# A change to a kernel

A Trainium2 kernel in raw Bass. Each change is traced through the code before it is run; then its result is given, and at the end why.

## The inputs

From the reference program:

~~~python
D_MODEL = 1024
BATCH = 1
SEQ = 256
DEPTH = 1
DEC_BATCH = 8
DEC_SEQ = 1
PAST_LEN = 1024
PAGE_SIZE = 128
SSM_EXPAND = 2
D_INNER = SSM_EXPAND * D_MODEL
SSM_HEAD_DIM = 64
SSM_HEADS = D_INNER // SSM_HEAD_DIM
SSM_GROUPS = 4
SSM_HEADS_PER_GROUP = SSM_HEADS // SSM_GROUPS
D_STATE = 128
CONV_WIDTH = 4
CONV_DIM = D_INNER + 2 * SSM_GROUPS * D_STATE
SSD_CHUNK = 128
ATTN_HEAD_DIM = 64
HEADS_PER_DIL_GROUP = 4
DIL_GROUPS = ((128, 1), (512, 4), (2048, 16))
N_ATTN_HEADS = HEADS_PER_DIL_GROUP * len(DIL_GROUPS)
ATTN_WIDTH = N_ATTN_HEADS * ATTN_HEAD_DIM
ATTN_OUT_WIDTH = HEADS_PER_DIL_GROUP * ATTN_HEAD_DIM
PROJ_SIZES = (D_INNER, CONV_DIM, SSM_HEADS, ATTN_WIDTH, ATTN_WIDTH, ATTN_WIDTH, D_MODEL, D_MODEL)
D_IN_PROJ = D_INNER + CONV_DIM + SSM_HEADS + 3 * ATTN_WIDTH + 2 * D_MODEL
N_EXPERTS = 32
TOP_K = 4
D_FF = D_MODEL
SWIGLU_LIMIT = 7.0
SWIGLU_ALPHA = 1.702
MOE_BLOCK = 128
ALPHA = (2.0 * DEPTH) ** 0.25
BETA = (8.0 * DEPTH) ** -0.25
~~~

The reference program's inputs, by name, type and shape:

~~~text
x_prompt: float32 [1, 256, 1024]
x_sample: float32 [8, 1, 1024]
state_ssm: float32 [1, 8, 32, 64, 128]
state_conv: float32 [1, 8, 3, 3072]
cache_kv_w128: float32 [1, 8, 128, 2, 4, 64]
cache_kv_w512: float32 [1, 8, 512, 2, 4, 64]
cache_kv_w2048: float32 [1, 8, 2048, 2, 4, 64]
w_in: float32 [1, 1024, 9504]
conv_w: float32 [1, 4, 3072]
conv_b: float32 [1, 3072]
dt_bias: float32 [1, 32]
a_log: float32 [1, 32]
d_skip: float32 [1, 32]
ssm_norm_g: float32 [1, 2048]
w_out_ssm: float32 [1, 2048, 1024]
w_out_attn: float32 [1, 256, 1024]
w_out: float32 [1, 1024, 1024]
ln1_g: float32 [1, 1024]
ln1_b: float32 [1, 1024]
w_router: float32 [1, 1024, 32]
b_router: float32 [1, 32]
w_gate_up: float32 [1, 32, 1024, 2048]
b_gate_up: float32 [1, 32, 2048]
w_down: float32 [1, 32, 1024, 1024]
b_down: float32 [1, 32, 1024]
ln2_g: float32 [1, 1024]
ln2_b: float32 [1, 1024]
~~~

## The kernel

This version passes the check below. Parts that the changes do not touch are left out, as marked.

~~~python
from contextlib import ExitStack
import numpy as np
import concourse.bass as bass
from concourse import mybir
F32 = mybir.dt.float32
F32R = mybir.dt.float32r
I32 = mybir.dt.int32
U32 = mybir.dt.uint32
ALU = mybir.AluOpType
ACT = mybir.ActivationFunctionType
X = mybir.AxisListType.X
P = 128
D = 1024
KT = D // P
TP, TS = 256, 8
T = TP + TS
INNER, HEADS, HP, NST, GROUPS = 2048, 32, 64, 128, 4
HPG = HEADS // GROUPS
CONV_DIM, CW = 3072, 4
CHUNK = 128
ZT, XT, QT, GT = 16, 24, 18, 16
# ... lines 22 to 26 left out
NH, DH, HG = 12, 64, 4
DIL = ((128, 1), (512, 4), (2048, 16))
PAST = 1024
SCALE = DH ** -0.5
# ... lines 31 to 35 left out
LIMIT, SW_ALPHA = 7.0, 1.702
# ... lines 37 to 40 left out
RING = 5
HL = 4
N_PROJ = 37
# ... lines 44 to 47 left out
SLOTS = 12
NQ, QW = 4, 32
def bc(ap, shape):
    return ap.broadcast_to(shape)
def build(nc, x_prompt, x_sample, state_ssm, state_conv, cache_kv_w128, cache_kv_w512, cache_kv_w2048, w_in,
          conv_w, conv_b, dt_bias, a_log, d_skip, ssm_norm_g, w_out_ssm, w_out_attn, w_out, ln1_g, ln1_b,
          w_router, b_router, w_gate_up, b_gate_up, w_down, b_down, ln2_g, ln2_b,
          y_prompt, y_sample, prompt_ssm, prompt_conv, prompt_kv0, prompt_kv1, prompt_kv2,
          sample_ssm, sample_conv, sample_kv0, sample_kv1, sample_kv2):
# ... lines 57 to 63 stand in the diff
        if name not in sems:
            sems[name] = keep.enter_context(nc.semaphore(name))
        return sems[name]
# ... lines 67 to 69 left out
        def then(self, ins):
            self.n = self.n + 1
            ins.then_inc(self.sem, 1)
            self.eng.wait_ge(self.sem, self.n)
    with keep:
        def sb(stack, name, shape, dt=F32):
            return stack.enter_context(nc.sbuf_tensor(name, shape, dt))
# ... lines 77 to 83 stand in the diff
            "pe_stage": ("params_psum", "dt_raw", "dt_psum", "qkvs_psum", "sturn_psum", "pj_psum", "so_psum",
                          "logits_psum", "rank_psum", "gmT_psum"),
        }
        def stage(name):
            return S(next(s for s, names in STAGES.items() if name in names))
        def reached(name):
            s, names = next((s, names) for s, names in STAGES.items() if name in names)
            return S(s), names.index(name) + 1
        ident = sb(keep, "ident", [P, P])
        ones = sb(keep, "ones", [P, P])
# ... lines 94 to 100 left out
        wlow = sb(keep, "wlow", [P, RING, CH], F32R)
        with ExitStack() as high_ring:
            wh = sb(high_ring, "wh", [P, HL, KT * P], F32R)
# ... lines 104 to 110 stand in the diff
                if words:
                    sb(spot, name + "_gap", [P, words])
                return sb(spot, name, shape, dt)
        SM, XB = 0, 912
        QK = XB + XT * T
        ZA = QK + QT * T
        SA = ZA + ZT * T
        XX = SA + 7680
        HA = XX + 2 * KT * T
# ... lines 120 to 126 left out
        xbc = place(XB, "xbc", [P, XT, T])
# ... lines 128 to 135 left out
        tail = place(QK, "tail", [11, XT, P])
        cs = place(QK + 12 * T, "cs", [P, XT, 32])
        rows = place(SA, "rows", [29, CONV_DIM])
# ... lines 139 to 146 stand in the diff
        btok = place(SA + 5120, "btok", [P, 2, P])
        cbm = place(SA + 5376, "cbm", [P, 2, P])
        ctile = place(SA + 5632, "ctile", [P, HPG, P])
# ... lines 150 to 161 left out
        bias = place(XB + 4224, "bias", [P, 2, 3 * P])
        rel = place(XB + 4992, "rel", [P, 3 * P])
        ast = place(XB + 5376, "ast", [P, 8, 2, NH])
        pT = place(XB + 5568, "pT", [P, 2, 3 * P])
# ... lines 166 to 182 stand in the diff
        xres = sb(moe, "xres", [P, 3, D])
# ... lines 184 to 247 left out
        a_scratch = nc.dram_tensor("a_scratch", (HEADS, TP), F32, kind="Internal").ap()
        def moe_slot(m):
            at = m % SLOTS
# ... lines 251 to 262 left out
        @block.sync
# ... lines 264 to 272 stand in the diff
                if n - RING < N_PROJ:
                    sp.wait_ge(S("tile_done"), 2 * (n - RING) + 2)
                else:
                    sp.wait_ge(S("native_used"), i - RING + 1)
                dst = wraw[:, n % RING, :]
# ... lines 278 to 281 left out
                elif i == N_SSM:
                    load(n, dst.rearrange("p (a c) -> p a c", a=2), w_out_attn[0].rearrange("(a p) c -> p a c", p=P))
                else:
                    r = 256 * (i - N_SSM - N_ATT)
                    load(n, dst.rearrange("p (a c) -> p a c", a=2), w_out[0, r:r + 256, :].rearrange("(a p) c -> p a c", p=P))
            for n in range(N_PROJ, N_PROJ + RING):
                native(n)
            sp.wait_ge(S("kvtok_ready"), 2)
            sp.wait_ge(S("qkvs_ready"), 2)
            for gi, (w, _) in enumerate(DIL):
                for kv in range(2):
# ... lines 293 to 296 left out
                    else:
                        sp.dma_start(prompt_kv[gi][0, 0, w - TP:w, kv].rearrange("(t p) h e -> p t (h e)", p=P),
                                     kvtok[:, :, f:f + 2, :].rearrange("p t f c -> p t (f c)")).then_inc(S("kv_out"), 16)
                    sp.dma_start(sample_kv[gi][0, :, w - 1, kv].rearrange("b h e -> b (h e)"),
# ... lines 301 to 306 stand in the diff
            def down(m, e, j):
                sp.dma_start(moe_slot(m).rearrange("p (a n) -> p a n", a=2),
                             wdn[bass.ds(e, 1), j * 256:(j + 1) * 256, :].rearrange("e (a p) n -> p (e a) n", p=P)).then_inc(
                    S(f"moe_in{m % SLOTS}"), 16)
            sp.wait_ge(S("oT_ready"), 3)
            sp.wait_ge(S("kv_out"), 16 * 12)
            for m in range(KT):
                gate_up(m, 0, m)
            for m in range(8, 20):
                if m == 8:
                    sp.wait_ge(S("branch_b"), KT // 2)
                elif m < SLOTS:
                    sp.wait_ge(S("native_used"), N_SSM + m - 8)
                else:
                    sp.wait_ge(S("chunk_used"), m - SLOTS + 1)
# ... lines 322 to 348 left out
        def _(pool):
# ... lines 350 to 354 left out
            g.memset(ident[:, :], 0.0).then_inc(S("pool_z"), 1)
            pool.wait_ge(S("pool_z"), 2)
            g.affine_select(out=ident[:, :], in_=ident[:, :], compare_op=ALU.not_equal, fill=1.0, base=0,
                            pattern=[[-1, P]], channel_multiplier=1).then_inc(S("ident_ready"), 1)
# ... lines 359 to 368 left out
            g.affine_select(out=later[:, :], in_=later[:, :], compare_op=ALU.is_ge, fill=0.0, base=0,
# ... lines 370 to 395 stand in the diff
                pool.wait_ge(S(f"hs_in{b % HSN}"), 16 * (b // HSN + 1))
                h = hs[:, b % HSN, :, :]
                own.then(g.tensor_tensor(h, h, bc(feat[:, :, 8 + b:9 + b], [P, ZT, P]), ALU.mult))
                pool.wait_ge(S("bx_ready"), b + 1)
                g.tensor_tensor(h, h, sprod[:, b % 2, :, :], ALU.add).then_inc(S("hnew_ready"), 1)
            def c_tile(gi):
                pool.wait_ge(S("cexp_done"), gi + 1)
                ct = xbc[:, C0 + gi, P:2 * P].unsqueeze(1)
                g.tensor_tensor(ctile[:, :, :], ctile[:, :, :], bc(ct, [P, HPG, P]), ALU.mult).then_inc(
                    S("ctile_ready"), 1)
            for it in range(2 * GROUPS):
# ... lines 407 to 439 stand in the diff
            g.iota(ecol[:, :], [[1, NE]], base=0, channel_multiplier=0,
                   allow_small_or_imprecise_dtypes=True).then_inc(S("ecol_ready"), 1)
# ... lines 442 to 444 left out
            g.iota(tabf[0:1, 0:MAX_BLK + 5], [[1, MAX_BLK + 5]], base=0, channel_multiplier=0,
                   allow_small_or_imprecise_dtypes=True).then_inc(S("ecol_ready"), 1)
            pool.wait_ge(S("pool_z"), 3)
            pool.wait_ge(*reached("table_ready"))
# ... lines 449 to 451 left out
            def row_in_block(n, e):
                g.tensor_tensor(sl[:, :], slot[:, :, bass.ds(e, 1)].rearrange("p t e -> p (t e)"),
                                bc(blkbase[:, 0:1], [P, 3]), ALU.subtract).then_inc(S("sl_ready"), 1)
# ... lines 455 to 466 left out
            with pool.Fori(1, nblk) as b:
# ... lines 468 to 470 left out
                columns(e)
# ... lines 472 to 478 stand in the diff
            own = Chain(act, "act_chain")
# ... lines 480 to 482 left out
            for k in range(KT):
                act.wait_ge(S("xT_psum"), k + 1)
                a.activation(xh[:, k, :], bank[k][:, 0:T], ACT.Copy).then_inc(S("xh_done"), 1)
                a.activation(xT[:, k, :], bank[k][:, 0:T], ACT.Copy).then_inc(S("xT_done"), 1)
            def high(m):
                raw_ready(act, m // 2)
                if m >= HL:
                    act.wait_ge(S("tile_done"), m - HL + 1)
                a.activation(high_of(m), half_of(wraw, m), ACT.Copy).then_inc(S("high_done"), 1)
            for m in range(HL):
                high(m)
            act.wait_ge(*reached("params_psum"))
            for i in range(2):
                a.activation(cs[:, 12 * i:12 * i + 12, 0:29], bank[i][:, 0:12 * 32].rearrange(
                    "p (f c) -> p f c", c=32)[:, :, 0:29], ACT.Copy).then_inc(S("params_ready"), 1)
            a.activation(bgu[:, :, :], bank[2].rearrange("p (f e) -> p f e", e=NE), ACT.Copy).then_inc(
                S("params_ready"), 1)
            a.activation(gn[:, :], bank[3][:, 0:ZT], ACT.Copy).then_inc(S("params_ready"), 1)
            act.wait_ge(*reached("dt_abs"))
            own.then(a.activation(dts[:, 1, :], dts[:, 1, :], ACT.Exp))
            a.activation(dts[:, 1, :], dts[:, 1, :], ACT.Ln, bias=1.0).then_inc(S("dt_ln"), 1)
            act.wait_ge(S("cols_in"), 48)
            a.activation(hcol[:, 2:3], hcol[:, 1:2], ACT.Exp).then_inc(S("dt_ln"), 1)
            def slot(m):
                act.wait_ge(S("tile_done"), m + 1)
                out = bank[6 + m % 2][:, 0:T]
# ... lines 509 to 519 stand in the diff
                elif m < G_AT:
                    a.activation(qkv[:, m - Q_AT, :], out, ACT.Copy).then_inc(S("bank_free"), 1)
                else:
                    a.activation(gates[:, m - G_AT, :], out, ACT.Sigmoid).then_inc(S("bank_free"), 1)
                if m + HL < NT:
                    high(m + HL)
            def conv_sigmoid(u):
# ... lines 527 to 533 stand in the diff
                if b >= HSN:
# ... lines 535 to 540 left out
            def decay_in(it):
# ... lines 542 to 544 left out
                src = a_scratch[gi * HPG:(gi + 1) * HPG, c * P:(c + 1) * P].unsqueeze(0).broadcast_to([P, HPG, P])
                act.dma_start(acb[:, it % 3, :, :], src).then_inc(S(f"acb_in{it % 3}"), 16)
# ... lines 547 to 556 left out
            for u in range(XT // 2):
                slot(2 * u)
                slot(2 * u + 1)
                if u == 0:
                    act.wait_ge(*reached("acum_ready"))
                    a.activation(dts[:, 4, 0:TP], dts[:, 4, 0:TP], ACT.Exp, scale=-1.0).then_inc(S("dt_exp"), 1)
                    a.activation(hcol[:, 4:5], acum[:, 1, P - 1:P], ACT.Exp).then_inc(S("dt_exp"), 1)
                    a.activation(dts[:, 7, 8:16], dts[:, 3, TP:T], ACT.Exp).then_inc(S("dt_exp"), 1)
                    act.dma_start(a_scratch, acum[:, :, :].rearrange("h c l -> h (c l)")).then_inc(S("a_out"), 16)
                if u == 2:
                    act.wait_ge(*reached("dt_psum"))
                    a.activation(dtok[:, :, :], bank[0][:, 0:6 * HEADS].rearrange("p (a h) -> p a h", a=6),
                                 ACT.Copy).then_inc(S("dtok_ready"), 1)
                    a.activation(feat[:, :, :], bank[1][:, 0:ZT * 17].rearrange("p (a h) -> p a h", a=ZT),
                                 ACT.Copy).then_inc(S("dtok_ready"), 1)
                    a.activation(dec1[:, :], bank[2][:, 0:HEADS], ACT.Copy).then_inc(S("dtok_ready"), 1)
                    act.wait_ge(S("a_out"), 16)
                    for it in range(3):
# ... lines 575 to 585 stand in the diff
            act.wait_ge(S("tail_ready"), 3)
# ... lines 587 to 591 left out
            def ssd_prepare(it):
# ... lines 593 to 596 left out
                a.activation(btok[:, it % 2, :], bank[1][:, 0:P], ACT.Copy).then_inc(S("btok_ready"), 1)
# ... lines 598 to 677 left out
            act.wait_ge(S("yz_ready"), GROUPS)
            for t in range(2):
                act.wait_ge(S("kv_psum"), t + 1)
                a.activation(kvtok[:, t, :, :], psum[:, 3 * t:3 * t + 3, :].rearrange("p b (f c) -> p (b f) c", c=P),
                             ACT.Copy).then_inc(S("kvtok_ready"), 1)
            slot(66)
            slot(67)
            act.wait_ge(*reached("qkvs_psum"))
            act.wait_ge(S("pssm_out"), 16 * GROUPS)
            a.activation(qkvs[:, 0:16, :], psum[0:TS, 0:4, :].rearrange("p b (f c) -> p (b f) c", c=P),
# ... lines 688 to 695 stand in the diff
                w, d = DIL[gi]
                n = min(P, PAST // d)
                v = caches[gi][0].rearrange("b (j d) t h e -> j b d t (h e)", d=d)
# ... lines 699 to 716 stand in the diff
                             accum_out=ast[:, 2, 0, h:h + 1])
                a.activation(pa[:, h, P:3 * P], pa[:, h, P:3 * P], ACT.Exp, bias=ast[:, 1, 1, h:h + 1],
                             accum_out=ast[:, 2, 1, h:h + 1]).then_inc(S("aexp_done"), 1)
            act.wait_ge(S("aexp_done"), NH)
# ... lines 721 to 730 stand in the diff
                a.activation(pT[:, n % 2, :], bank[n % 2][:, 0:3 * P], ACT.Copy).then_inc(S("pT_ready"), 1)
            act.wait_ge(*reached("sarg_ready"))
            a.activation(ss[:, :, :], ss[:, :, :], ACT.Exp).then_inc(stage("sexp_done"), 1)
            act.wait_ge(*reached("ssum_ready"))
            a.activation(sst[:, 3, :], sst[:, 2, :], ACT.Ln).then_inc(stage("sln_done"), 1)
# ... lines 736 to 748 stand in the diff
            act.dma_start(xres[0:TS, 2, :], x_sample.rearrange("b s d -> (b s) d")).then_inc(S("xres_in"), 16)
            act.dma_start(lnp[:, 0, :], ln1_g.broadcast_to([P, D])).then_inc(S("xres_in"), 16)
            act.dma_start(lnp[:, 1, :], ln1_b.broadcast_to([P, D])).then_inc(S("xres_in"), 16)
            act.dma_start(wr[:, :, :], w_router[0].rearrange("(k p) e -> p k e", p=P)).then_inc(S("router_in"), 16)
            act.dma_start(br[:, :], b_router.broadcast_to([P, NE])).then_inc(S("router_in"), 16)
            act.dma_start(bdn[:, :], b_down[0]).then_inc(S("router_in"), 16)
            def deviation(t, nth):
                r = P if t < 2 else TS
                act.wait_ge(S("var_ready"), GROUPS + nth + 1)
# ... lines 758 to 760 left out
            act.wait_ge(*reached("x1_ready"))
            act.dma_start(lnp[:, 0, :], ln2_g.broadcast_to([P, D])).then_inc(S("ln2_in"), 16)
            act.dma_start(lnp[:, 1, :], ln2_b.broadcast_to([P, D])).then_inc(S("ln2_in"), 16)
# ... lines 764 to 772 left out
            def sigmoid(b):
                act.wait_ge(S("gate_in"), b + 1)
                a.activation(sg[:, :, :], hb[:, :].rearrange("p (h u c) -> p h u c", h=2, u=2)[:, :, 0, :], ACT.Sigmoid,
                             scale=SW_ALPHA).then_inc(S("sig_done"), 1)
# ... lines 777 to 803 left out
        def _(dve):
# ... lines 805 to 835 left out
            last.then_inc(stage("acum_ready"), 1)
            v.tensor_copy(dts[:, 7, 0:8], dts[:, 2, TP:T]).then_inc(S("dt_ready"), 1)
            v.tensor_copy(dts[:, 7, 16:17], hcol[:, 3:4]).then_inc(S("dt_ready"), 1)
            dve.wait_ge(S("dt_exp"), 3)
            v.tensor_tensor(dts[:, 5, 0:TP], dts[:, 4, 0:TP], dts[:, 2, 0:TP], ALU.mult).then_inc(S("dt_ready"), 1)
            v.tensor_scalar(dts[:, 6, 0:HEADS], ident[0:HEADS, 0:HEADS], hcol[:, 4:5], None, ALU.mult).then_inc(
                S("dt_ready"), 1)
            steps = Chain(dve, "conv_steps")
            def convolve(u):
# ... lines 845 to 851 stand in the diff
                                               op0=ALU.mult, op1=ALU.add)
                        st = w[:, 5:29].rearrange("p (b j) -> p b j", j=3)[:, :, 3 - m]
                        last = v.scalar_tensor_tensor(out=t[:, TP:T], in0=st, scalar=wk, in1=t[:, TP:T],
                                                      op0=ALU.mult, op1=ALU.add)
                    if m < CW - 1:
                        steps.then(last)
# ... lines 858 to 870 stand in the diff
            v.tensor_tensor(xdts[:, :, :], xs_, feat[:, :, 0:TS], ALU.mult)
            own.then(v.tensor_tensor(xskip[:, :, :], xs_, bc(feat[:, :, 16:17], [P, ZT, TS]), ALU.mult))
# ... lines 873 to 1001 left out
            def merge_weights(st, n, dims, ready):
# ... lines 1003 to 1011 left out
                last.then_inc(stage(ready[1]), 1)
                dve.wait_ge(*reached(ready[2]))
# ... lines 1014 to 1022 left out
            def gated_a(pair):
                dve.wait_ge(S("native_used"), 2 * pair + 2)
                if pair == 0:
# ... lines 1026 to 1053 stand in the diff
            vs = qkvs[:, 12:18, :].rearrange("b f c -> b (f c)")
            own.then(v.tensor_tensor(selfo[:, :], qs, ks, ALU.mult))
            own.then(v.tensor_reduce(ss[:, :, P:P + 1], selfo[:, :].rearrange("b (h e) -> b h e", e=DH), X, ALU.add))
            own.then(v.tensor_scalar(ss[:, :, P:P + 1], ss[:, :, P:P + 1], SCALE, None, ALU.mult))
            dve.wait_ge(*reached("sturn_psum"))
# ... lines 1059 to 1072 stand in the diff
            own.then(v.tensor_tensor(sst_of(7), sst_of(5), sst_of(6), ALU.mult))
            own.then(v.tensor_tensor(ss[:, :, :], ss[:, :, :], bc(sst[:, 7, :].unsqueeze(2), [TS, NH, P + 1]), ALU.mult))
            v.tensor_copy(sst[:, 1, :], sst[:, 7, :]).then_inc(stage("sp_ready"), 1)
            own.then(v.tensor_tensor(selfo[:, :].rearrange("b (h e) -> b h e", e=DH),
                                     vs.rearrange("b (h e) -> b h e", e=DH),
# ... lines 1078 to 1094 stand in the diff
                gb = gates[:, KT + 2 * pair:KT + 2 * pair + 2, :]
                own.then(v.tensor_tensor(gb, psum[:, 2 * pair:2 * pair + 2, 0:T], gb, ALU.mult))
# ... lines 1097 to 1254 left out
        def _(pe):
            mm = nc.tensor.matmul
            tr = nc.tensor.transpose
# ... lines 1258 to 1287 left out
                last.then_inc(S("tile_done"), 1)
# ... lines 1289 to 1291 left out
            def conv_tails(u):
# ... lines 1293 to 1295 left out
                for f in (2 * u, 2 * u + 1):
                    at = bank[3 + f // 4] if f < 12 else bank[f // 4 - 3]
# ... lines 1298 to 1304 left out
            for a_, k in enumerate((2, 3, 5)):
                for c in range(2):
                    src = acum[:, c, :] if k == 3 else dts[:, k, c * P:(c + 1) * P]
# ... lines 1308 to 1418 left out
            def from_ssm(n):
                pair, r = divmod(n, 4)
                c = N_PROJ + 2 * pair + r // 2
                if n == 0:
                    pe.wait_ge(*reached("norm_done"))
                    pe.wait_ge(S("bank_free"), NT)
                if r == 0 and pair:
                    pe.wait_ge(S("a_read"), pair)
                if r % 2 == 0:
                    raw_ready(pe, c)
                w = wraw[:, c % RING, :].rearrange("p (k n) -> p k n", k=KT)
                for odd in range(2):
                    for k in range(4 * (r % 2), 4 * (r % 2) + 4):
                        last = mm(bank[6 + odd][:, 0:T], w[:, k, odd * P:(odd + 1) * P], zz[:, KT * (r // 2) + k, :],
                                  start=(r == 0 and k == 0), stop=(r == 3 and k == KT - 1))
                if r % 2:
                    last.then_inc(S("native_used"), 1)
# ... lines 1436 to 1442 stand in the diff
                    last = tr(bank[n % 2][:, blk * P:(blk + 1) * P], pa[:, h, blk * P:(blk + 1) * P], ident[:, :])
                last.then_inc(S("pturn_psum"), 1)
            def weights_times_v(m):
                hg, gi = divmod(m, 3)
                pe.wait_ge(S("pT_ready"), m + 1)
                rows_ = slice(DH * (hg % 2), DH * (hg % 2) + DH)
                cols = slice((hg // 2) * P, (hg // 2) * P + P)
                vcol = slice((hg % 2) * DH, (hg % 2) * DH + DH)
                vt = kvtok[:, :, 6 + 2 * gi + hg // 2, vcol]
                mm(bank[2][rows_, cols], vt[:, 0, :], pT[:, m % 2, 0:P], start=(gi == 0), stop=(gi == 2))
# ... lines 1453 to 1458 stand in the diff
            scores(2)
            scores(3)
            unit(36)
            for n in range(4):
# ... lines 1463 to 1504 stand in the diff
                return wraw[:, n % RING, :].rearrange("p (a n) -> p a n", a=2)
            from_ssm(15)
            pe.wait_ge(S("oT_ready"), 3)
# ... lines 1508 to 1569 left out
            def gather(n):
                pe.wait_ge(S("oneh_ready"), n + 1)
                for h in range(2):
                    for t in range(3):
                        for q in range(NQ):
                            src = x1[:, t, :].rearrange("p (k q i) -> p q k i", q=NQ, i=QW)[:, q, :, :]
                            last = mm(bank[0][q * QW:(q + 1) * QW, 256 * h:256 * h + 256], oneh[:, t, h * QW:(h + 1) * QW],
                                      src, start=(t == 0), stop=(t == 2))
# ... lines 1578 to 1649 left out
~~~

## The check

Each version is built for the chip and then run in the instruction-level simulator with its race detector on. The run must end, and the outputs must be finite and agree with the reference within bounds. A version can fail by a data race, a semaphore race, a deadlock, NaN or inf, wrong values, a read of memory that it has not written, or a refusal by the build. The simulator fills memory that was never written with NaN and refuses most reads of bytes that still belong to an earlier tile.

## Change 1, to the kernel above

~~~diff
--- before.py
+++ after.py
@@ -57,7 +57,6 @@
     caches = (cache_kv_w128, cache_kv_w512, cache_kv_w2048)
     prompt_kv = (prompt_kv0, prompt_kv1, prompt_kv2)
     sample_kv = (sample_kv0, sample_kv1, sample_kv2)
-    q_scratch = nc.dram_tensor("q_scratch", (TS, NH * DH), F32, kind="Internal").ap()
     keep = ExitStack()
     sems = {}
     def S(name):
@@ -77,7 +76,7 @@
         psum = keep.enter_context(nc.psum_tensor("psum", [P, 8, 512], F32))
         bank = [psum[:, i, :] for i in range(8)]
         STAGES = {
-            "act_stage": ("aln_done", "aw_done", "sexp_done", "sln_done", "sw_done", "so_copied", "gexp_done", "gmT_ready"),
+            "act_stage": ("aln_done", "aw_done", "sexp_done", "sln_done", "sw_done", "gexp_done", "gmT_ready"),
             "dve_stage": ("dt_abs", "acum_ready", "ys_done", "norm_done", "adiff_ready", "coef_ready",
                           "sarg_ready", "ssum_ready", "sdiff_ready", "sp_ready", "selfo_ready", "x1_ready",
                           "mask_ready", "gdiff_ready", "gm_ready", "table_ready"),
@@ -104,7 +103,8 @@
         with ExitStack() as high_ring:
             whm = sb(high_ring, "whm", [P, 2, CH])
         with ExitStack() as high_ring:
-            vsel01 = sb(high_ring, "vsel01", [P, 2, TS, 256])
+            keys2 = sb(high_ring, "keys2", [P, TS, 256])
+            vsel0 = sb(high_ring, "vsel0", [P, TS, 256])
         sb(keep, "wh_room", [P, 2 * CH])
         def place(words, name, shape, dt=F32):
             with ExitStack() as spot:
@@ -139,8 +139,8 @@
         dts = place(SA + 3072, "dts", [HEADS, 8, T])
         bgu_rows = place(SA + 5184, "bgu_rows", [NE, 2 * FF])
         gn_rows = place(SA + 7232, "gn_rows", [ZT, P])
-        ctmp = place(HA + 4096, "ctmp", [P, 2, 2, T])
-        csig = place(HA + 5152, "csig", [P, 2, 2, T])
+        ctmp = place(HA + 4096, "ctmp", [P, 3, 2, T])
+        csig = place(HA + 5680, "csig", [P, 2, 2, T])
         acb = place(SA, "acb", [P, 3, HPG, P])
         xdt = place(SA + 3072, "xdt", [P, 2, 512])
         xw = place(SA + 4096, "xw", [P, 2, 512])
@@ -166,17 +166,24 @@
         reli = bias[:, 0, :].bitcast(I32)
         relb = bias[:, 1, :].bitcast(I32)
         pa = place(HA + 4096, "pa", [P, NH, 3 * P])
-        kq = place(HA, "kq", [P, 2, TS, 256])
+        keys01 = place(HA, "keys01", [P, 2, TS, 256])
+        vsel2 = place(HA, "vsel2", [P, TS, 256])
+        qk = place(QK, "qk", [P, 2, 3, 256])
+        pj = place(QK + 1536, "pj", [P, TS, 3, QW])
+        sown = place(QK + 2304, "sown", [P, 2, 256])
+        own_head = place(QK + 2816, "own_head", [P, NQ])
+        own_token = place(QK + 2824, "own_token", [P, NQ])
         qkvs = place(SA + 4224, "qkvs", [TS, QT, P])
         oT = place(SA + 6528, "oT", [P, 2, T])
         sst = place(SA + 7056, "sst", [TS, 8, NH])
         stok = place(SA + 7152, "stok", [P, NH, TS])
-        pj = place(SA + 7248, "pj", [P, NH, TS])
         sback = place(SA + 7344, "sback", [TS, P])
-        vsel2 = place(XX, "vsel2", [P, TS, 256])
+        vsel1 = place(XX, "vsel1", [P, TS, 256])
         ss = place(XX + 2048, "ss", [TS, NH, P + 1])
         selfo = place(SM, "selfo", [TS, NH * DH])
-        vsel = (vsel01[:, 0], vsel01[:, 1], vsel2[:, :, :])
+        keys_of = (keys01[:, 0], keys01[:, 1], keys2[:, :, :])
+        vsel = (vsel0[:, :, :], vsel1[:, :, :], vsel2[:, :, :])
+        own_rows = ident[:, :].rearrange("p (q r) -> p q r", r=QW)
         wmh = place(HA, "wmh", [P, 4, CH])
         wmx = place(XX, "wmx", [P, 2, CH])
         moe = ExitStack()
@@ -264,9 +271,22 @@
         def _(sp):
             def load(n, dst, src):
                 sp.dma_start(dst, src).then_inc(S(f"raw_landed{n % RING}"), 16)
+            def move_cache(n):
+                b, part = divmod(n, 6)
+                gi, i, of = (2, part, 4) if part < 4 else (5 - part, 0, 1)
+                w = DIL[gi][0]
+                row = 2 * HG * DH
+                words = (w - 1) * row // of
+                src = caches[gi][0, b].rearrange("w t h e -> (w t h e)")[row + i * words:row + (i + 1) * words]
+                dst = sample_kv[gi][0, b].rearrange("w t h e -> (w t h e)")[i * words:(i + 1) * words]
+                sp.dma_start(dst.rearrange("(p c) -> p c", p=P), src.rearrange("(p c) -> p c", p=P)).then_inc(
+                    S("copies_out"), 16)
+            pieces = iter(range(6 * TS))
             for u in range(N_PROJ):
                 if u >= RING:
                     sp.wait_ge(S("tile_done"), 2 * (u - RING) + 2)
+                    if u % 2 or u > 16:
+                        move_cache(next(pieces))
                 load(u, wraw[:, u % RING, :].rearrange("p (k n) -> p k n", k=KT), w_in_v[:, :, w_in_col(u):w_in_col(u) + 256])
             def native(n):
                 i = n - N_PROJ
@@ -301,6 +321,11 @@
                                  qkvs[:, 6 + f:8 + f, :].rearrange("b f c -> b (f c)")).then_inc(S("kv_out"), 16)
             for n in range(N_PROJ + RING, N_PROJ + N_SSM + N_ATT + N_OUT):
                 native(n)
+                for k in range(3):
+                    if n % 2 or k < 2:
+                        n_piece = next(pieces, None)
+                        if n_piece is not None:
+                            move_cache(n_piece)
             def gate_up(m, e, k):
                 sp.dma_start(moe_slot(m), wgu[bass.ds(e, 1), k * P:(k + 1) * P, :].rearrange("a p n -> p (a n)")).then_inc(
                     S(f"moe_in{m % SLOTS}"), 16)
@@ -370,26 +395,10 @@
                             pattern=[[1, P]], channel_multiplier=-1).then_inc(S("consts_ready"), 1)
             g.iota(iota64[:, :], [[1, BLK]], base=0, channel_multiplier=0,
                    allow_small_or_imprecise_dtypes=True).then_inc(S("consts_ready"), 1)
-            def move_cache(b):
-                for gi, (w, _) in enumerate(DIL):
-                    row = 2 * HG * DH
-                    words = (w - 1) * row // 16
-                    run = words // max(1, -(-words // 15000))
-                    while words % run:
-                        run -= 1
-                    src = caches[gi][0, b].rearrange("w t h e -> (w t h e)")[row:w * row]
-                    dst = sample_kv[gi][0, b].rearrange("w t h e -> (w t h e)")[0:(w - 1) * row]
-                    g.dma_start(dst.rearrange("(p r c) -> p r c", p=16, c=run),
-                                src.rearrange("(p r c) -> p r c", p=16, c=run)).then_inc(S("copies_out"), 16)
             for u in range(XT // 2):
-                if u == 1:
-                    pool.wait_ge(S("tile_done"), 4)
-                    move_cache(0)
-                if u == 6:
-                    move_cache(1)
                 pool.wait_ge(S("csig_done"), u + 1)
                 pool.wait_ge(S("tail_psum"), u + 1)
-                g.tensor_tensor(xbc[:, 2 * u:2 * u + 2, :], ctmp[:, u % 2, :, :], csig[:, u % 2, :, :],
+                g.tensor_tensor(xbc[:, 2 * u:2 * u + 2, :], ctmp[:, u % 3, :, :], csig[:, u % 2, :, :],
                                 ALU.mult).then_inc(S("conv_done"), 1)
             def new_state(b):
                 pool.wait_ge(S("dtok_ready"), 3)
@@ -407,33 +416,27 @@
                 if it % 2 == 0:
                     c_tile(it // 2)
                 new_state(it)
-                if it == 3:
-                    move_cache(2)
-            pool.wait_ge(S("zero_ready"), 1)
+            pool.wait_ge(S("yz_ready"), GROUPS)
+            for blk, base in enumerate((0, P, 0)):
+                g.iota(reli[:, blk * P:(blk + 1) * P], [[-1, P]], base=base,
+                       channel_multiplier=1).then_inc(S("rel_ready"), 1)
+            pool.wait_ge(S("pssm_out"), 16 * GROUPS)
+            g.iota(sback[:, :], [[-1, P]], base=P, channel_multiplier=0,
+                   allow_small_or_imprecise_dtypes=True).then_inc(S("rel_ready"), 1)
+            pool.wait_ge(S("scores_psum"), NH)
+            pool.wait_ge(S("qkvs_ready"), 2)
+            g.memset(pj[:, :, :, :], 0.0).then_inc(S("pj_clear"), 1)
+            pool.wait_ge(*reached("coef_ready"))
+            for hg in range(HG):
+                for gi in range(3):
+                    h = gi * HG + hg
+                    g.tensor_scalar(pa[:, h, P:3 * P], pa[:, h, P:3 * P], ast[:, 7, 1, h:h + 1], None,
+                                    ALU.mult).then_inc(S("pa_ready"), 1)
             for gi, (w, _) in enumerate(DIL):
                 if w > TP:
                     dst = prompt_kv[gi][0, 0, 0:w - TP].rearrange("(p a) t h e -> p a (t h e)", p=P)
                     g.dma_start(dst, bc(zero[:, :].unsqueeze(1), [P, (w - TP) // P, 512])).then_inc(
-                        S("copies_out"), 16)
-            move_cache(3)
-            pool.wait_ge(S("yz_ready"), GROUPS)
-            for blk, base in enumerate((0, P, 0)):
-                g.iota(reli[:, blk * P:(blk + 1) * P], [[-1, P]], base=base,
-                       channel_multiplier=1).then_inc(S("rel_ready"), 1)
-            move_cache(4)
-            pool.wait_ge(*reached("coef_ready"))
-            for hg in range(HG):
-                for gi in range(3):
-                    h = gi * HG + hg
-                    g.tensor_scalar(pa[:, h, 0:P], pa[:, h, 0:P], ast[:, 7, 0, h:h + 1], None, ALU.mult)
-                    g.tensor_scalar(pa[:, h, P:3 * P], pa[:, h, P:3 * P], ast[:, 7, 1, h:h + 1], None,
-                                    ALU.mult).then_inc(S("pa_ready"), 1)
-            g.iota(sback[:, :], [[-1, P]], base=P, channel_multiplier=0,
-                   allow_small_or_imprecise_dtypes=True).then_inc(S("rel_ready"), 1)
-            move_cache(5)
-            move_cache(6)
-            pool.wait_ge(S("oT_ready"), 3)
-            move_cache(7)
+                        S("zeros_out"), 16)
             pool.wait_ge(*reached("x1_ready"))
             g.memset(blkbase[:, :], 0.0).then_inc(S("pool_z"), 1)
             own.then(g.tensor_tensor(strict[:, :], later[:, :], ident[:, :], ALU.subtract))
@@ -472,7 +475,8 @@
                 e2 = expert_of(b + 1)
                 pool.wait_ge(S("oneh_ready"), b + 1)
                 row_in_block(b + 1, e2)
-            pool.wait_ge(S("copies_out"), 16 * (3 * TS + 2))
+            pool.wait_ge(S("copies_out"), 16 * 6 * TS)
+            pool.wait_ge(S("zeros_out"), 32)
         @block.scalar
         def _(act):
             a = nc.scalar
@@ -509,11 +513,11 @@
                 if m < XT:
                     u, k = divmod(m, 2)
                     act.wait_ge(S("params_ready"), 4)
-                    if u >= 2:
-                        act.wait_ge(S("conv_done"), u - 1)
+                    if u >= 3:
+                        act.wait_ge(S("conv_done"), u - 2)
                     w = cs[:, conv_tile(m), :]
                     a.activation(xbc[:, m, :], out, ACT.Copy)
-                    a.activation(ctmp[:, u % 2, k, :], out, ACT.Identity, bias=w[:, 4:5], scale=w[:, 3:4]).then_inc(
+                    a.activation(ctmp[:, u % 3, k, :], out, ACT.Identity, bias=w[:, 4:5], scale=w[:, 3:4]).then_inc(
                         S("bank_free"), 1)
                 elif m < Q_AT:
                     a.activation(zz[:, m - Z_AT, :], out, ACT.Copy).then_inc(S("bank_free"), 1)
@@ -527,7 +531,7 @@
                 act.wait_ge(S("ctmp_done"), u + 1)
                 if u >= 2:
                     act.wait_ge(S("conv_done"), u - 1)
-                a.activation(csig[:, u % 2, :, :], ctmp[:, u % 2, :, :], ACT.Sigmoid).then_inc(S("csig_done"), 1)
+                a.activation(csig[:, u % 2, :, :], ctmp[:, u % 3, :, :], ACT.Sigmoid).then_inc(S("csig_done"), 1)
             def state_dram(t, b):
                 return t[0, b].rearrange("(i q) p n -> (q p) i n", q=2)
             def state_in(b):
@@ -575,11 +579,12 @@
                         decay_in(it)
                     for b in range(HSN):
                         state_in(b)
-                if u:
-                    conv_sigmoid(u - 1)
+                if u >= 2:
+                    conv_sigmoid(u - 2)
                 if u == 7:
                     tails_out(0)
             slot(XT)
+            conv_sigmoid(10)
             slot(XT + 1)
             conv_sigmoid(11)
             tails_out(1)
@@ -688,8 +693,6 @@
                          ACT.Copy).then_inc(S("qkvs_ready"), 1)
             a.activation(qkvs[:, 16:18, :], bank[4][0:TS, 0:2 * P].rearrange("p (f c) -> p f c", c=P),
                          ACT.Copy).then_inc(S("qkvs_ready"), 1)
-            act.wait_ge(S("qkvs_ready"), 2)
-            act.dma_start(q_scratch, qkvs[:, 0:6, :].rearrange("b f c -> b (f c)")).then_inc(S("q_out"), 16)
             for m in range(68, NT):
                 slot(m)
             def cached(gi, kv):
@@ -699,18 +702,19 @@
                 return n, v[P - n:P, :, 0, kv, :]
             def load_keys(gi):
                 n, kc = cached(gi, 0)
-                act.dma_start(kq[0:n, 0, :, :], kc).then_inc(S("keys_in"), 16)
-                act.dma_start(kq[0:n, 1, :, :], q_scratch[:, gi * 256:(gi + 1) * 256].unsqueeze(0).broadcast_to(
-                    [n, TS, 256])).then_inc(S("keys_in"), 16)
-            act.wait_ge(S("q_out"), 16)
+                act.dma_start(keys_of[gi][0:n], kc).then_inc(S("keys_in"), 16)
+            def load_values(gi):
+                n, vc = cached(gi, 1)
+                act.dma_start(vsel[gi][0:n], vc).then_inc(S("vsel_in"), 16)
             for i in range(HSN):
                 act.wait_ge(S(f"hs_out{i}"), 16 * (TS // HSN))
             act.wait_ge(S("hs_read"), TS)
             load_keys(0)
+            load_keys(1)
             act.wait_ge(S("tile_done"), NT)
-            for gi in range(3):
-                n, vc = cached(gi, 1)
-                act.dma_start(vsel[gi][0:n], vc).then_inc(S("vsel_in"), 16)
+            load_keys(2)
+            load_values(0)
+            load_values(1)
             for h in range(NH):
                 act.wait_ge(S("amax_ready"), h + 1)
                 a.activation(pa[:, h, 0:P], pa[:, h, 0:P], ACT.Exp, bias=ast[:, 1, 0, h:h + 1],
@@ -721,10 +725,20 @@
             a.activation(ast[:, 3, :, :], ast[:, 2, :, :], ACT.Ln).then_inc(stage("aln_done"), 1)
             act.wait_ge(*reached("adiff_ready"))
             a.activation(ast[:, 5, :, :], ast[:, 5, :, :], ACT.Exp).then_inc(stage("aw_done"), 1)
+            act.wait_ge(*reached("coef_ready"))
+            def scaled(n):
+                hg, gi = divmod(n, 3)
+                h = gi * HG + hg
+                a.activation(pa[:, h, 0:P], pa[:, h, 0:P], ACT.Copy, scale=ast[:, 7, 0, h:h + 1]).then_inc(
+                    S("pa_first"), 1)
+            scaled(0)
+            scaled(1)
             for n in range(NH):
-                if n in (2, 6):
-                    act.wait_ge(S("qk_done"), 1 + n // 4)
-                    load_keys(1 + n // 4)
+                if n + 2 < NH:
+                    scaled(n + 2)
+                if n == 4:
+                    act.wait_ge(S("qk_done"), TS)
+                    load_values(2)
                 act.wait_ge(S("pturn_psum"), n + 1)
                 if n >= 2:
                     act.wait_ge(S("pv_done"), n - 1)
@@ -736,13 +750,12 @@
             act.wait_ge(*reached("sdiff_ready"))
             a.activation(sst[:, 5, :], sst[:, 5, :], ACT.Exp).then_inc(stage("sw_done"), 1)
             act.wait_ge(*reached("pj_psum"))
+            act.wait_ge(S("pj_clear"), 1)
             for gi, (_, d) in enumerate(DIL):
                 n = min(P, PAST // d)
-                a.activation(pj[0:n, 4 * gi:4 * gi + 4, :], bank[3][0:n, 32 * gi:32 * gi + 32].rearrange(
-                    "p (h b) -> p h b", b=TS), ACT.Copy).then_inc(S("pj_ready"), 1)
-            act.wait_ge(*reached("so_psum"))
-            a.activation(oT[:, :, TP:T], bank[4][:, 0:2 * TS].rearrange("p (f b) -> p f b", b=TS),
-                         ACT.Copy).then_inc(stage("so_copied"), 1)
+                a.activation(pj[0:n, :, gi, 0:HG].rearrange("p b h -> p h b"),
+                             bank[2][0:n, 256 + 32 * gi:256 + 32 * gi + 32].rearrange("p (h b) -> p h b", b=TS),
+                             ACT.Copy).then_inc(S("pj_ready"), 1)
             act.wait_ge(S("oT_ready"), 3)
             act.wait_ge(S("kv_out"), 16 * 12)
             act.dma_start(xres[:, 0:2, :], x_prompt[0].rearrange("(t p) d -> p t d", p=P)).then_inc(S("xres_in"), 16)
@@ -845,7 +858,7 @@
                 dve.wait_ge(S("bank_free"), 2 * u + 2)
                 for m in range(1, CW):
                     for k in range(2):
-                        x, t = xbc[:, 2 * u + k, :], ctmp[:, u % 2, k, :]
+                        x, t = xbc[:, 2 * u + k, :], ctmp[:, u % 3, k, :]
                         w = cs[:, conv_tile(2 * u + k), :]
                         wk = w[:, 3 - m:4 - m]
                         v.scalar_tensor_tensor(out=t[:, m:TP], in0=x[:, 0:TP - m], scalar=wk, in1=t[:, m:TP],
@@ -858,13 +871,13 @@
                 last.then_inc(S("ctmp_done"), 1)
             dve.wait_ge(S("params_ready"), 4)
             for u in range(XT // 2):
+                if u:
+                    convolve(u - 1)
                 low(2 * u + 4)
                 low(2 * u + 5)
-                if u:
-                    convolve(u - 1)
+            convolve(11)
             low(28)
             low(29)
-            convolve(11)
             dve.wait_ge(S("dtok_ready"), 3)
             dve.wait_ge(S("conv_done"), 12)
             xs_ = xbc[:, X0:X0 + ZT, TP:T]
@@ -1026,28 +1039,40 @@
                     dve.wait_ge(S("bank_free"), NT)
                 ga = gates[:, 2 * pair:2 * pair + 2, :]
                 v.tensor_tensor(ga, psum[:, 6:8, 0:T], ga, ALU.mult).then_inc(S("a_read"), 1)
+            keys = [min(P, PAST // d) for _, d in DIL]
+            dve.wait_ge(S("scores_psum"), NH)
+            own.then(v.tensor_reduce(own_token[:, :], own_rows, X, ALU.add))
+            own.then(v.tensor_reduce(own_head[:, :], own_rows[:, :, 0:NQ].rearrange("p q h -> p h q"), X, ALU.add))
+            def query_times_keys(b):
+                dve.wait_ge(S("q_psum"), b + 1)
+                if b == 0:
+                    dve.wait_ge(S("keys_in"), 48)
+                at = 2 * (b % 2)
+                pr = qk[:, b % 2, :, :]
+                if b >= 2:
+                    dve.wait_ge(S("qk_done"), b - 1)
+                v.tensor_tensor(pr[:, 0:2, :], keys01[:, :, b, :], bank[at].rearrange("p (g c) -> p g c", g=2), ALU.mult)
+                v.tensor_tensor(pr[0:keys[2], 2, :], keys2[0:keys[2], b, :], bank[at + 1][0:keys[2], 0:256],
+                                ALU.mult).then_inc(S("qk_made"), 1)
+                dve.wait_ge(S("qk_made"), b + 1)
+                v.tensor_reduce(stok[:, 0:2 * HG, b:b + 1], pr[:, 0:2, :].rearrange("p g (h e) -> p (g h) e", e=DH), X, ALU.add)
+                v.tensor_reduce(stok[0:keys[2], 2 * HG:NH, b:b + 1],
+                                pr[0:keys[2], 2, :].rearrange("p (h e) -> p h e", e=DH), X, ALU.add).then_inc(S("qk_done"), 1)
+            for b in range(TS // 2):
+                query_times_keys(b)
+                if b == 1:
+                    gated_a(0)
             merge_weights(ast_of, P, 2, ("aln_done", "adiff_ready", "aw_done"))
             v.tensor_tensor(ast_of(7), ast_of(5), ast_of(6), ALU.mult).then_inc(stage("coef_ready"), 1)
-            gated_a(0)
-            keys = [min(P, PAST // d) for _, d in DIL]
+            for b in range(TS // 2, TS):
+                query_times_keys(b)
+            gated_a(1)
             dve.wait_ge(S("rel_ready"), 4)
             for gi, (w, d) in enumerate(DIL):
                 n = keys[gi]
-                keys_, q_ = kq[0:n, 0, :, :], kq[0:n, 1, :, :]
-                if gi == 2:
-                    gated_a(1)
-                dve.wait_ge(S("keys_in"), 32 * gi + 32)
-                own.then(v.tensor_tensor(q_, q_, keys_, ALU.mult))
-                v.tensor_reduce(stok[0:n, gi * HG:(gi + 1) * HG, :].rearrange("p h b -> p b h"),
-                                q_.rearrange("p b (h e) -> p b h e", e=DH), X, ALU.add).then_inc(
-                    S("qk_done"), 1)
                 for h in range(gi * HG, (gi + 1) * HG):
                     last = v.tensor_scalar(ss[:, h, 0:n], sback[:, P - n:P], -SLOPES[h] * d, None, ALU.mult)
-                own.then(last)
-            dve.wait_ge(S("pv_done"), NH)
-            for t in range(2):
-                v.tensor_copy(oT[:, :, t * P:(t + 1) * P],
-                              bank[2 + t][:, 0:2 * P].rearrange("p (f i) -> p f i", f=2)).then_inc(S("oT_ready"), 1)
+            own.then(last)
             own.then(v.memset(ss[:, 2 * HG:NH, keys[2]:P], NEG))
             qs = qkvs[:, 0:6, :].rearrange("b f c -> b (f c)")
             ks = qkvs[:, 6:12, :].rearrange("b f c -> b (f c)")
@@ -1059,14 +1084,16 @@
             for gi in range(3):
                 n = keys[gi]
                 part = ss[:, gi * HG:(gi + 1) * HG, 0:n]
-                last = v.scalar_tensor_tensor(out=part, in0=bank[gi][0:TS, :].rearrange("b (h j) -> b h j", j=P)[:, :, 0:n],
-                                              scalar=SCALE, in1=part, op0=ALU.mult, op1=ALU.add)
+                at = bank[3][0:TS, 256:512] if gi == 2 else bank[4 + gi][0:TS, :]
+                last = v.scalar_tensor_tensor(out=part, in0=at.rearrange("b (h j) -> b h j", j=n), scalar=SCALE, in1=part,
+                                              op0=ALU.mult, op1=ALU.add)
             own.then(last)
             own.then(v.tensor_reduce(sst[:, 0, :], ss[:, :, :], X, ALU.max))
             v.tensor_tensor(ss[:, :, :], ss[:, :, :], bc(sst[:, 0, :].unsqueeze(2), [TS, NH, P + 1]),
                             ALU.subtract).then_inc(stage("sarg_ready"), 1)
             dve.wait_ge(*reached("sexp_done"))
             v.tensor_reduce(sst[:, 2, :], ss[:, :, :], X, ALU.add).then_inc(stage("ssum_ready"), 1)
+            gated_a(2)
             def sst_of(k, gi=None):
                 return sst[:, k, :] if gi is None else sst[:, k, gi * HG:(gi + 1) * HG]
             merge_weights(sst_of, TS, 1, ("sln_done", "sdiff_ready", "sw_done"))
@@ -1078,17 +1105,18 @@
                                      bc(ss[:, :, P:P + 1], [TS, NH, DH]), ALU.mult))
             own.then(v.tensor_tensor(selfo[:, 0:256], selfo[:, 0:256], selfo[:, 256:512], ALU.add))
             v.tensor_tensor(selfo[:, 0:256], selfo[:, 0:256], selfo[:, 512:768], ALU.add).then_inc(stage("selfo_ready"), 1)
-            gated_a(2)
-            dve.wait_ge(S("vsel_in"), 48)
-            for gi in range(3):
-                n = keys[gi]
-                dve.wait_ge(S("pj_ready"), gi + 1)
-                vv = vsel[gi][0:n].rearrange("p b (h e) -> p b h e", e=DH)
-                pp = pj[0:n, gi * HG:(gi + 1) * HG, :].rearrange("p h b -> p b h").unsqueeze(3)
-                v.tensor_tensor(vv, vv, bc(pp, [n, TS, HG, DH]), ALU.mult).then_inc(S("pvs_ready"), 1)
-            dve.wait_ge(*reached("so_copied"))
-            v.tensor_tensor(oT[:, :, TP:T], oT[:, :, TP:T], bank[5][:, 0:2 * TS].rearrange("p (f b) -> p f b", b=TS),
-                            ALU.add).then_inc(S("oT_ready"), 1)
+            dve.wait_ge(S("pv_done"), NH)
+            for t in range(2):
+                v.tensor_copy(oT[:, :, t * P:(t + 1) * P],
+                              bank[2 + t][:, 0:2 * P].rearrange("p (f i) -> p f i", f=2)).then_inc(S("oT_ready"), 1)
+            dve.wait_ge(S("pvs_psum"), 1)
+            v.tensor_tensor(sown[:, :, :].rearrange("p r (h e) -> p r h e", e=DH),
+                            bank[5].rearrange("p (r h e) -> p r h e", r=2, e=DH),
+                            bc(own_head[:, :].unsqueeze(1).unsqueeze(3), [P, 2, HG, DH]), ALU.mult).then_inc(
+                S("sown_ready"), 1)
+            dve.wait_ge(*reached("so_psum"))
+            v.tensor_copy(oT[:, :, TP:T], bank[4][:, 0:2 * TS].rearrange("p (f b) -> p f b", b=TS)).then_inc(
+                S("oT_ready"), 1)
             gated_a(3)
             for pair in range(KT // 2):
                 dve.wait_ge(S("branch_b"), pair + 1)
@@ -1436,7 +1464,10 @@
             def weights_turn(n):
                 hg, gi = divmod(n, 3)
                 h = gi * HG + hg
+                pe.wait_ge(S("pa_first"), n + 1)
                 pe.wait_ge(S("pa_ready"), n + 1)
+                if n == 0:
+                    pe.wait_ge(S("qk_made"), TS)
                 if n >= 2:
                     pe.wait_ge(S("pT_ready"), n - 1)
                 for blk in range(3):
@@ -1453,6 +1484,14 @@
                 mm(bank[3][rows_, cols], vt[:, 0, :], pT[:, m % 2, P:2 * P], start=(gi == 0), stop=False)
                 mm(bank[3][rows_, cols], vt[:, 1, :], pT[:, m % 2, 2 * P:3 * P], start=False,
                    stop=(gi == 2)).then_inc(S("pv_done"), 1)
+            def query_spread(b):
+                if b >= 2:
+                    pe.wait_ge(S("qk_made"), b - 1)
+                one = bc(ident[0:TS, b:b + 1], [TS, P])
+                q = qkvs[:, 0:6, :].rearrange("b f c -> b (f c)")
+                at = 2 * (b % 2)
+                mm(bank[at], one, q[:, 0:512], start=True, stop=True)
+                mm(bank[at + 1][:, 0:256], one, q[:, 512:768], start=True, stop=True).then_inc(S("q_psum"), 1)
             scores(0)
             scores(1)
             unit(35)
@@ -1463,42 +1502,54 @@
                 scores(4 + 2 * n)
                 scores(5 + 2 * n)
                 from_ssm(n)
+            query_spread(0)
+            query_spread(1)
+            from_ssm(4)
+            for b in range(2, TS):
+                query_spread(b)
+                if b % 2:
+                    from_ssm(4 + b // 2)
+            keys = [min(P, PAST // d) for _, d in DIL]
             for n in range(NH + 1):
+                if n == 4:
+                    pe.wait_ge(S("qk_done"), TS)
+                    pe.wait_ge(S("score_read"), NH)
+                    for h in range(NH):
+                        gi, hg = divmod(h, HG)
+                        k = keys[gi]
+                        at = bank[3][0:TS, 256 + hg * k:256 + hg * k + k] if gi == 2 else bank[4 + gi][0:TS, hg * k:hg * k + k]
+                        last = tr(at, stok[0:k, h, :], ident[0:k, 0:k])
+                    last.then_inc(stage("sturn_psum"), 1)
                 if n < NH:
                     weights_turn(n)
                 if n:
                     weights_times_v(n - 1)
-                if n in (1, 3, 5, 7, 9, 11):
-                    from_ssm(4 + n // 2)
-            from_ssm(10)
-            from_ssm(11)
-            keys = [min(P, PAST // d) for _, d in DIL]
-            for h in range(NH):
-                gi = h // HG
-                pe.wait_ge(S("qk_done"), gi + 1)
-                if h == 2 * HG:
-                    pe.wait_ge(S("oT_ready"), 1)
-                last = tr(bank[gi][0:TS, (h % HG) * P:(h % HG) * P + keys[gi]], stok[0:keys[gi], h, :],
-                          ident[0:keys[gi], 0:keys[gi]])
-            last.then_inc(stage("sturn_psum"), 1)
+                if n in (2, 5, 8, 11):
+                    from_ssm(8 + n // 3)
             from_ssm(12)
-            from_ssm(13)
             pe.wait_ge(*reached("sp_ready"))
-            pe.wait_ge(S("oT_ready"), 2)
             for h in range(NH):
                 n = keys[h // HG]
-                last = tr(bank[3][0:n, TS * h:TS * h + TS], ss[:, h, 0:n], ident[0:TS, 0:TS])
+                last = tr(bank[2][0:n, 256 + TS * h:256 + TS * h + TS], ss[:, h, 0:n], ident[0:TS, 0:TS])
             last.then_inc(stage("pj_psum"), 1)
+            from_ssm(13)
+            pe.wait_ge(S("vsel_in"), 48)
+            pe.wait_ge(S("pj_ready"), 3)
+            for r in range(2):
+                for gi in range(3):
+                    for q in range(NQ):
+                        b = NQ * r + q
+                        last = mm(bank[5][q * QW:(q + 1) * QW, 256 * r:256 * r + 256], pj[0:keys[gi], b, gi, :],
+                                  vsel[gi][0:keys[gi], b, :], start=(gi == 0), stop=(gi == 2))
+            last.then_inc(S("pvs_psum"), 1)
             from_ssm(14)
             pe.wait_ge(*reached("selfo_ready"))
+            pe.wait_ge(S("sown_ready"), 1)
             for f in range(2):
-                tr(bank[5][:, TS * f:TS * f + TS], selfo[:, f * P:(f + 1) * P], ident[0:TS, 0:TS])
-            pe.wait_ge(S("pvs_ready"), 3)
-            for b in range(TS):
-                for f in range(2):
-                    for gi in range(3):
-                        last = mm(bank[4][:, TS * f + b:TS * f + b + 1], vsel[gi][0:keys[gi], b, f * P:(f + 1) * P],
-                                  ones[0:keys[gi], 0:1], start=(gi == 0), stop=(gi == 2))
+                mm(bank[4][:, TS * f:TS * f + TS], selfo[:, f * P:(f + 1) * P], ident[0:TS, 0:TS], start=True, stop=False)
+                for r in range(2):
+                    last = mm(bank[4][:, TS * f + NQ * r:TS * f + NQ * r + NQ], sown[:, r, f * P:(f + 1) * P],
+                              own_token[:, :], start=False, stop=True)
             last.then_inc(stage("so_psum"), 1)
             def raw_slices(n):
                 raw_ready(pe, n)
~~~

### Trace

1. Hunks in order.
   - `q_scratch` and `so_copied` go.
   - `vsel01` becomes `keys2` plus `vsel0`.
   - `ctmp` gets three slots, and `csig` moves to HA+5680.
   - `kq` becomes `keys01`/`vsel2` at HA. `vsel1` sits at XX, and `qk`, `pj`, `sown`, `own_head`, `own_token` sit at QK.
   - Cache moves go from Pool to SP as 48 `pieces`, counted by `copies_out`. The zero fills now count on `zeros_out`.
   - Pool makes `sback` earlier, clears `pj`, and scales only blocks 1 and 2 of `pa`.
   - ACT delays `conv_sigmoid`, loads keys and values, scales block 0 (`pa_first`), and fills `pj` from bank 2.
   - DVE gets `query_times_keys` (banks 0 to 3), reads turned scores from banks 4, 5, 3, and makes `sown` from bank 5.
   - PE gets `query_spread`, an earlier `sturn`, `pvs` in bank 5 and `so` in bank 4.

2. Do the placed sizes overlap?
   - `ctmp` is 3·2·264 = 1584 words, so it ends at HA+5680, where `csig` starts.
   - `keys2` plus `vsel0` is 2·2048 words, the same as `vsel01`.
   - `qk` is 1536 words, `pj` is 768 (ends at 2304), and `sown` is 512 (ends at 2816). `own_head` takes 4 words there, and `own_token` is at 2824.
   - `keys01` is 4096 words and ends where `pa` begins. These abut cleanly.

3. Does the three-slot `ctmp` ring hold?
   - At u = 3, `slot(6)` waits `conv_done` 1. It needs `conv_sigmoid(0)`, issued at u = 2, so it can be met. It then overwrites slot 0.
   - At u = 11, the wait is `conv_done` 9, and `conv_sigmoid(8)` was issued at u = 10.
   - Sigmoids 10 and 11 follow explicitly, so all twelve are made.
   - `csig` keeps two slots with the wait `conv_done` u−1, which frees slot u%2.
   - DVE `convolve(u - 1)` waits `bank_free` 2u. Tile 2u−1 needs `low(2u-1)`, made in an earlier trip. No cycle shows.

4. Shapes of `move_cache` on SP.
   - `divmod(n, 6)` gives b = 0..7 over n = 0..47.
   - Parts 0 to 3 take gi = 2 with 2047·512/4 = 262016 words, which is 2047 per partition.
   - Part 4 takes gi = 1 with 261632 words (2044 per partition), and part 5 takes gi = 0 with 65024 (508).
   - Each divides by 128, and the bytes of the moved rows are disjoint. Each DMA adds 16.

5. How many pieces are consumed in the projection loop? The condition is `u >= RING` and `u % 2 or u > 16`, with RING = 5 and N_PROJ = 37. The odd u from 5 to 15 give 6; u = 16 gives none; u = 17..36 give 20. Total 26.

6. How many in the native loop? It runs from N_PROJ + RING = 42 up to N_PROJ + N_SSM + N_ATT + N_OUT.
   - `from_ssm` uses `c = N_PROJ + 2 * pair + r // 2`. With pair ≤ 3 the chunks are 37 to 44, so N_SSM = 8.
   - `elif i == N_SSM` loads `w_out_attn`, whose 256 rows are one chunk, so N_ATT = 1.
   - The N_OUT constant is on a left-out line. A chunk is 256 rows of `w_out`; a 1024-row matrix gives four.
   - The printed expert loads agree. Slot 8 waits `branch_b`, and slots 9 to 11 wait `native_used` N_SSM+1..+3. That fits a last ring of attention chunk 45 and output chunks 46 to 49. Eight output chunks would leave other contents in the ring, and these waits would not protect them.
   - The loop is therefore n = 42..49. Odd n (43, 45, 47, 49) take k = 0, 1, 2: 12 pieces. Even n (42, 44, 46, 48) take k = 0, 1: 8. Total 20.

7. Is the generator drained elsewhere? 26 + 20 = 46, but `range(6 * TS)` has 48. Nothing else in the diff calls `next(pieces...)`. Left-out lines are unchanged, and the name does not exist in the old code, so they cannot use it. `next(pieces, None)` only covers too many trips, not too few. Pieces 46 and 47 are b = 7, parts 4 and 5: the last row's w512 and w128 caches.

8. Who waits for them? Pool ends with `pool.wait_ge(S("copies_out"), 16 * 6 * TS)`, which is 768. The increments total 46·16 = 736. The zero fills now count on `zeros_out` (two DMAs, 32, matched), so they no longer help. Pool can never pass this wait.

9. Query products. `query_spread(b)` writes banks 2(b%2) and +1 and waits `qk_made` b−1 from b = 2; DVE waits `q_psum` b+1. At b = 2, the b = 0 product has been read. At b = 7, `qk_made` 6 covers b = 5. `qk` slot reuse waits `qk_done` b−1. Which banks `scores` uses is on left-out lines, so whether banks 0 to 3 are free of unread scores is not shown.

10. Do accumulation bits survive the early turn? At n = 4 the transposes hit bank 3, columns 256..511. The Trainium skill's PSUM page says a `first_mm` write clears the bits of bank × quadrant. Groups m = 0..2 are closed, and m = 3 starts afterwards with `start=True`, so nothing is lost. Bank 4's f = 1 start clears a finished f = 0 group. Bank 5 finishes r = 0 before r = 1.

11. Are PE and DVE apart on banks 2 and 3? PE writes `bank[2]` columns 256.. after `sp_ready`. DVE, after raising `sp_ready`, copies `bank[2][:, 0:2 * P]` into `oT`. The old wait on `oT_ready` 2 is gone, and nothing printed replaces it. Likewise DVE reads bank 3 scores after `sturn_psum` while `weights_times_v` still writes bank 3. Columns are disjoint, but the same PSUM page calls two engines in one bank × quadrant at once a collision. This depends on timing, and on whether the detector works by bank or by bytes.

12. Own-head and own-token masks. `own_token[p,q]` is 1 where p//32 = q, and `own_head[p,h]` is 1 where p%32 = h. All 128 rows of bank 5 are written, because `pj` pads to 32 columns with zeros by `memset`, ordered by `pj_clear`. The result is finite.

13. Weighing. The shortfall of 32 on `copies_out` holds on every schedule: Pool waits for ever at its end. The bank sharing of step 11 is the competing fault and would be met earlier if overlap in one bank is reported, but it is only possible. The forecast is a hang at Pool's final wait.

Verdict before the run: it deadlocks (chance of passing: 7 in 100).

### Result

The version failed with a data race.

~~~text
PsumBankConflict: PSUM bank conflict (core 0): PE WRITE(psum) and the earlier DVE READ(psum) both use PSUM bank 3, partitions 0-31, and nothing orders them: the earlier instruction is DVE instruction #524 and engine PE is only synchronized with DVE instructions through #505.
Prior Instruction I-2680 : DVE TensorScalarPtr out=[dt.float32@ss_set+1032:[[1548, 8], [129, 4], [1, 64]]] in=[dt.float32@psum_set+1792:[[4096, 8], [1, 256]], 0.125, dt.float32@ss_set+1032:[[1548, 8], [129, 4], [1, 64]]] op0=AluOpType.mult reverse0=False op1=AluOpType.add reverse1=False apply_transpose=False is_tensor_scalar_addr=False is_scalar_tensor_tensor=True is_tensor_tensor_scan=False negate_second_output=False  update:S[dve_chain]++1
Current Instruction I-5761 :  PE Matmult out=[dt.float32@psum_set+1664:[[4096, 64], [1, 128]]] in=[dt.float32@pT_set+128:[[768, 128], [1, 128]], dt.float32@kvtok_set+896:[[3072, 128], [1, 64]]] start_tensor_calc=True stop_tensor_calc=False tile_size=(128, 64) tile_position=(0, 0) 
  Fi
~~~

## Why change 1 failed

Another version passed the same check. Against the failing version (the hunks that bear on the fault; one other is left out):

~~~diff
--- before.py
+++ after.py
@@ -306,6 +306,7 @@
                     load(n, dst.rearrange("p (a c) -> p a c", a=2), w_out[0, r:r + 256, :].rearrange("(a p) c -> p a c", p=P))
             for n in range(N_PROJ, N_PROJ + RING):
                 native(n)
+                move_cache(next(pieces))
             sp.wait_ge(S("kvtok_ready"), 2)
             sp.wait_ge(S("qkvs_ready"), 2)
             for gi, (w, _) in enumerate(DIL):
@@ -321,11 +322,8 @@
                                  qkvs[:, 6 + f:8 + f, :].rearrange("b f c -> b (f c)")).then_inc(S("kv_out"), 16)
             for n in range(N_PROJ + RING, N_PROJ + N_SSM + N_ATT + N_OUT):
                 native(n)
-                for k in range(3):
-                    if n % 2 or k < 2:
-                        n_piece = next(pieces, None)
-                        if n_piece is not None:
-                            move_cache(n_piece)
+                for _ in range(3 if n == N_PROJ + RING else 2):
+                    move_cache(next(pieces))
             def gate_up(m, e, k):
                 sp.dma_start(moe_slot(m), wgu[bass.ds(e, 1), k * P:(k + 1) * P, :].rearrange("a p n -> p (a n)")).then_inc(
                     S(f"moe_in{m % SLOTS}"), 16)
@@ -754,7 +752,7 @@
             for gi, (_, d) in enumerate(DIL):
                 n = min(P, PAST // d)
                 a.activation(pj[0:n, :, gi, 0:HG].rearrange("p b h -> p h b"),
-                             bank[2][0:n, 256 + 32 * gi:256 + 32 * gi + 32].rearrange("p (h b) -> p h b", b=TS),
+                             bank[0][0:n, 32 * gi:32 * gi + 32].rearrange("p (h b) -> p h b", b=TS),
                              ACT.Copy).then_inc(S("pj_ready"), 1)
             act.wait_ge(S("oT_ready"), 3)
             act.wait_ge(S("kv_out"), 16 * 12)
@@ -1084,7 +1082,7 @@
             for gi in range(3):
                 n = keys[gi]
                 part = ss[:, gi * HG:(gi + 1) * HG, 0:n]
-                at = bank[3][0:TS, 256:512] if gi == 2 else bank[4 + gi][0:TS, :]
+                at = bank[4][QW:QW + TS, 0:256] if gi == 2 else bank[4 + gi][0:TS, :]
                 last = v.scalar_tensor_tensor(out=part, in0=at.rearrange("b (h j) -> b h j", j=n), scalar=SCALE, in1=part,
                                               op0=ALU.mult, op1=ALU.add)
             own.then(last)
@@ -1517,8 +1515,8 @@
                     for h in range(NH):
                         gi, hg = divmod(h, HG)
                         k = keys[gi]
-                        at = bank[3][0:TS, 256 + hg * k:256 + hg * k + k] if gi == 2 else bank[4 + gi][0:TS, hg * k:hg * k + k]
-                        last = tr(at, stok[0:k, h, :], ident[0:k, 0:k])
+                        at = bank[4][QW:QW + TS, hg * k:hg * k + k] if gi == 2 else bank[4 + gi][0:TS, hg * k:hg * k + k]
+                        last = (mm if gi == 2 else tr)(at, stok[0:k, h, :], ident[0:k, 0:k])
                     last.then_inc(stage("sturn_psum"), 1)
                 if n < NH:
                     weights_turn(n)
@@ -1528,9 +1526,10 @@
                     from_ssm(8 + n // 3)
             from_ssm(12)
             pe.wait_ge(*reached("sp_ready"))
+            pe.wait_ge(S("pT_ready"), NH)
             for h in range(NH):
                 n = keys[h // HG]
-                last = tr(bank[2][0:n, 256 + TS * h:256 + TS * h + TS], ss[:, h, 0:n], ident[0:TS, 0:TS])
+                last = tr(bank[0][0:n, TS * h:TS * h + TS], ss[:, h, 0:n], ident[0:TS, 0:TS])
             last.then_inc(stage("pj_psum"), 1)
             from_ssm(13)
             pe.wait_ge(S("vsel_in"), 48)
~~~

At n = 4 PE turns the group 2 scores into `bank[3][0:TS, 256 + hg * k:256 + hg * k + k]` and raises `sturn_psum`. DVE then reads `bank[3][0:TS, 256:512]`: I-2680, `psum_set+1792` = 3·512 + 256, partitions 0-7. PE meanwhile goes on with `weights_times_v`. I-5761 writes `psum_set+1664` (bank 3, columns 128-255, partitions 0-63, start set), which is m = 6. Its waits, such as `pT_ready`, lead back to DVE only through #505, while the read is #524.

The deciding rule is in the message and the Trainium skill's PSUM page: accesses by two engines must be ordered by bank × quadrant, not by address, so disjoint columns do not help.

The kernel before the change made these turns after all the products, in banks 0 to 2, with the turns into bank 2 behind `pe.wait_ge(S("oT_ready"), 1)`, and turned the sample weights into bank 3 only behind `oT_ready` 2.

The repair cures the fault: group 2 goes to `bank[4][QW:QW + TS, ...]`, away from the products. Its sibling, the weights turned into bank 2 against the `oT` copy, moves to bank 0 behind `pT_ready` NH.

A chip would be harmed if the two overlap in time: the page reports error 1004 and mostly wrong data for colliding readers.

The trace in hindsight. Step 11 found the reported pair and its bank 2 sibling, but left open whether the check goes "by bank or by bytes" and called the fault timing dependent. Step 13 then ranked it as "only possible". The PSUM page, cited in step 11 itself, gives bank × quadrant. The printed waits already showed no edge from DVE's read to any later `weights_times_v`, so the missing order did not depend on timing. The check's own list names a data race among the failures, and this one lies long before Pool's last wait.

The second fault of steps 5 to 8 holds. The repair issues 26 + 5 + 3 + 2·7 = 48 pieces for the unchanged wait of 768, which fits the eight trips of step 6; the failing version had 26 + 20 = 46. Its hang at 736 was not run. The passing version has neither that shortfall nor the sharing of banks 2 and 3.

To carry over. When turned data moves into spare columns of a PSUM bank where products still accumulate, look for a wait ordering the other engine's read with each later write to that bank × quadrant, and rank a missing one ahead of a hang at the kernel's end.
